# A change to a kernel

A Trainium2 kernel in raw Bass. Each change is traced through the code before it is run; then its result is given, and at the end why.

## The inputs

From the reference program:

~~~python
D_MODEL = 1024
BATCH = 1
SEQ = 256
DEPTH = 2
HEAD_DIM = 64
NA_HEADS = 8
DIFF_HEADS = 4
GQA_Q_HEADS = 8
GQA_KV_HEADS = 2
BRANCH_WIDTH = 512
N_BRANCHES = 3
D_FF = 2816
GRID_W = 64
NA_WIN_ROWS = 8
NA_WIN_COLS = 16
WINDOW = 128
BLOCK = 128
T5_BUCKETS = 32
T5_MAX_DIST = 128
T5_HEADS = DIFF_HEADS + GQA_Q_HEADS
NEG_INF = -1e30
EPS = 1e-6
PROJ_SPLITS = (
    NA_HEADS * HEAD_DIM, NA_HEADS * HEAD_DIM, NA_HEADS * HEAD_DIM,
    DIFF_HEADS * 2 * HEAD_DIM, DIFF_HEADS * 2 * HEAD_DIM, DIFF_HEADS * 2 * HEAD_DIM,
    GQA_Q_HEADS * HEAD_DIM, GQA_KV_HEADS * HEAD_DIM, GQA_KV_HEADS * HEAD_DIM,
)
W_IN_COLS = sum(PROJ_SPLITS)
PROJ_OFFSETS = tuple(sum(PROJ_SPLITS[:i + 1]) for i in range(len(PROJ_SPLITS) - 1))
DEPTH_2 = 1
CTX_LEN = 256
ATTN_HEADS = 8
ATTN_KV_HEADS = 2
GQA_GROUP = ATTN_HEADS // ATTN_KV_HEADS
RET_HEADS = 4
RET_QK_DIM = 64
RET_V_DIM = 128
ATTN_WIDTH = ATTN_HEADS * HEAD_DIM
RET_WIDTH = RET_HEADS * RET_V_DIM
PROJ_DIM = sum(PROJ_SIZES)
def setup_inputs(seed=0):
    out = dict(first_inputs(seed))
    for name, value in second_inputs(seed + 1).items():
        if name != "x":
            out[name + "_2"] = value
    return out
def setup_inputs(seed=0):
    import zlib
    import numpy as np
    out = dict(_drawn_inputs(seed))
    spreads = {}
    factors = {'b_gate': 8.0,
     'na_rpb': 3.671,
     'diff_subln_g': 3.543,
     'gqa_sink': 8.0,
     'b_ada_2': 5.007,
     'norm1_g_2': 3.627,
     'attn_q_norm_2': 8.0,
     'attn_k_norm_2': 8.0,
     'ret_gn_g_2': 5.542,
     'ret_gn_b_2': 8.0,
     'norm2_g_2': 3.077,
     'moe_b_grp_2': 8.0,
     'moe_b_exp_2': 7.673}
    for name, (base, spread) in spreads.items():
        noise = np.random.default_rng([zlib.crc32(name.encode()), seed]).standard_normal(out[name].shape)
        drawn = base * np.exp(spread * noise) if base else spread * noise
        out[name] = jnp.asarray(drawn.astype(out[name].dtype))
    for name, factor in factors.items():
        out[name] = (out[name] * factor).astype(out[name].dtype)
    return out
~~~

## The kernel

This version passes the check below. Parts that the changes do not touch are left out, as marked.

~~~python
import math
from contextlib import ExitStack
import numpy as np
import concourse.bass as bass
from concourse import mybir
ALU = mybir.AluOpType
ACT = mybir.ActivationFunctionType
F32 = mybir.dt.float32
FR = mybir.dt.float32r
U32 = mybir.dt.uint32
I32 = mybir.dt.int32
AX = mybir.AxisListType
P = 128
T = 256
TT = T // P
D = 1024
KD = D // P
# ... lines 18 to 20 left out
HD = 64
# ... lines 22 to 29 left out
SLOTS = 64
QUAD = 4
BLOCKS = -(-((T * TOP_K + EXPERTS * (SLOTS - 1)) // SLOTS) // QUAD) * QUAD
# ... lines 33 to 36 left out
ZONE = 4 * (2304 + 22 * 256 + 12 * 256 + 16 * 256 + 3072 + 4608 + 2048 + 1024)
# ... lines 38 to 42 left out
WORK = 4
CONST = {}
# ... lines 45 to 51 left out
CONST_KEPT = CONST_N - 1024
# ... lines 53 to 60 left out
def constants():
    c = np.zeros((P, CONST_N + 3 * P), np.float32)
    def put(name, a):
        at, n = CONST[name]
# ... lines 65 to 73 left out
    row, col = (t // 64).astype(np.float32), (t % 64).astype(np.float32)
# ... lines 75 to 189 left out
class Turns:
    def __init__(self):
        self.n = 0
    def bank(self):
        return WORK + self.n % WORK
# ... lines 195 to 197 left out
def build(nc, I, out):
    ctx = ExitStack()
    with ctx:
        def sb(name, shape, dt=F32):
            return ctx.enter_context(nc.sbuf_tensor(name, shape, dt))
        def ev(name):
            return ctx.enter_context(nc.semaphore(name))
        ps = ctx.enter_context(nc.psum_tensor("ps", [P, 8, 512], F32))
# ... lines 206 to 210 left out
        xT = sb("xT", [P, KD, T])
        mT = sb("mT", [P, KD, T])
        rs = sb("rs", [P, T])
        rstd = sb("rstd", [P, T])
        rstd_of = sb("rstd_of", [P, TT])
        C = sb("C", [P, CONST_KEPT])
        ones = sb("ones", [P, P])
        vec = sb("vec", [P, 256])
        eps = sb("eps", [P, 1])
# ... lines 220 to 222 left out
        sm = sb("sm", [P, 4, 2])
# ... lines 224 to 227 left out
        lamt = sb("lamt", [P, 8])
# ... lines 229 to 262 left out
        V, QK, yT, gT, Z, T5, S, PT, hh = zone(
            ("V", [P, TT, 1152], F32), ("QK", [P, 22, T], F32), ("yT", [P, 12, T], F32), ("gT", [P, 16, T], F32),
            ("Z", [P, NA_H, 6 * 64], F32), ("T5", [P, 12, 3 * P], F32), ("S", [P, 4, 2 * T], F32),
            ("PT", [P, 2, 2 * T], F32), ("hh", [P, KD, T], FR))
# ... lines 267 to 272 left out
        hT = zone(("gap", [P, ZONE // 4], F32), ("hT", [P, KD, T], F32))[1]
        h2h, h2l, XT, Sel, Sel_a, SelW, SelW_a, SelT, sgE, hidE, hidT, yS, \
            place, slot, blocks, scan, first, ring_zone = zone(
            ("h2h", [P, TT, D], FR), ("h2l", [P, TT, D], FR), ("XT", [P, 2, KD, QUAD * SLOTS], F32),
            ("Sel", [P, TT, 2 * P], FR), ("Sel_a", [P, TT, 2 * P], F32), ("SelW", [P, 2, TT, P], F32),
            ("SelW_a", [P, TT, P], F32), ("SelT", [P, 2, T], F32),
            ("sgE", [P, 512], F32), ("hidE", [P, 512], F32), ("hidT", [P, HIDDEN, P], F32), ("yS", [P, D], F32),
# ... lines 280 to 284 left out
        xtok = flat(mT[:, :, :]).rearrange("p (a n) -> p a n", a=TT)
        ctok = flat(gT[:, 0:8, :]).rearrange("p (a n) -> p a n", a=TT)
        otok = flat(mT[:, :, :]).rearrange("p (a n) -> p a n", a=TT)
# ... lines 288 to 303 left out
        tmpD = flat(mT[:, :, :])[:, 0:512]
        earlier, slot_no = moe_const[:, 0:P], moe_const[:, P:3 * P]
        def by_part(a, j):
            at = (j % 2) * 64
            return a[:, j // 2, :].rearrange("p (k m) -> p k m", k=KD)[:, :, at:at + 64]
        def const(name, rows=P):
            at, n = CONST[name]
            return C[0:rows, at:at + n]
        def col(name, k=0):
            return vec[:, VEC[name][0] + k:VEC[name][0] + k + 1]
        def cols(name):
# ... lines 315 to 320 stand in the diff
        t5_rep = nc.dram_tensor("t5_rep", (12, P, 512), F32, kind="Internal").ap()
        def load_na(queue, l):
            for half in range(2):
                first = l * NA_H * NA_SHIFTS * NA_ROW + (1 - half) * P + NA_SHIFTS - 1
                for h in range(NA_H):
                    src = bass.AP(tensor=na_rep.tensor, offset=first + h * NA_SHIFTS * NA_ROW,
# ... lines 327 to 329 left out
        mod_scr = nc.dram_tensor("mod_scr", (D,), F32, kind="Internal").ap()
# ... lines 331 to 343 left out
        sum_ready = ev("sum_of_squares_ready")
        part_ready = ev("partial_sums_ready")
# ... lines 346 to 351 left out
        sq_ready = ev("squares_ready")
# ... lines 353 to 413 left out
        selw_ready = ev("weighted_selection_ready")
        route_a = ev("route_arg")
        route_e = ev("route_exp")
        route = ev("route_ready")
        last_ready = ev("last_results_ready")
        last_norm = ev("last_norm_factor_ready")
# ... lines 420 to 426 stand in the diff
        ada_loaded = [ev(f"ada_loaded{i}") for i in range(2)]
        ada_used = ev("ada_used")
        plan = stream_plan()
        split_at = [i for i, piece in enumerate(plan) if piece[0] in SPLIT]
        split_no = {i: n for n, i in enumerate(split_at)}
        plain_no = {i: n for n, i in enumerate(i for i in range(len(plan)) if i not in split_no)}
# ... lines 433 to 435 left out
        def piece_place(i):
# ... lines 437 to 443 left out
            else:
                tile = (hl_place[:, :], flat(mT[:, :, :]), flat(hT[:, :, :]))[n - RING_OVER - RING_ZONE]
# ... lines 446 to 453 left out
        def piece_source(kind, key, c, half):
            if kind == "ffn_down":
                w = I["ffn_w_down"][key[0], key[1]]
                at = (2 * c + half) * P
                return w[at:at + P, :].rearrange("(k p) n -> p k n", p=P)
            if kind == "w_branch":
                return I["w_branch"][key, c // 4].rearrange("(k p) n -> p k n", p=P)[:, :, (c % 4) * 256:(c % 4 + 1) * 256]
            if kind in ("ffn_gate", "ffn_up"):
                w = I["ffn_w_gate" if kind == "ffn_gate" else "ffn_w_up"][key[0], key[1]]
            elif kind in ("moe_gate", "moe_up"):
                w = I["moe_w_gate_2" if kind == "moe_gate" else "moe_w_up_2"][0, bass.ds(key, 1)]
                return w.rearrange("o (p k) n -> p (o k) n", k=KD)[:, 4 * c:4 * c + 4, :]
            elif kind == "moe_down":
                w = I["moe_w_down_2"][0, bass.ds(key, 1)]
                return w.rearrange("o (p k) n -> p (o k) n", k=HIDDEN)[:, 2 * c:2 * c + 2, :]
            else:
                w = {"w_in": I["w_in"], "w_gate": I["w_gate"], "w_o": I["w_o"],
                     "w_in2": I["w_in_2"], "w_out2": I["w_out_2"]}[kind][key]
            return w.rearrange("(k p) n -> p k n", p=P)[:, 4 * half:4 * half + 4, c * 256:(c + 1) * 256]
        @block.sync
        def _(sp):
            due = Due()
            sp.dma_start(C[:, 0:P], I["consts"][:, 0:P]).then_inc(first_loads, 16)
            sp.dma_start(xtok, I["x"][0].rearrange("(a p) n -> p a n", p=P)).then_inc(xload, 16)
            sp.dma_start(vrow[0:48, 0, :], I["norm_g"].rearrange("l i (k p) -> (l i k) p", p=P)).then_inc(first_loads, 16)
            def spread(dst, src, n):
                row = bass.AP(tensor=src.tensor, offset=0, ap=[[0, P], [1, n]])
                sp.dma_start(dst, row).then_inc(loads, 16)
            def later_loads():
                sp.dma_start(C[:, P:CONST_KEPT], I["consts"][:, P:CONST_KEPT]).then_inc(loads, 16)
                sp.dma_start(PT[0:12, 1, :], I["consts"][0:12, CONST_KEPT + 512:CONST_N]).then_inc(loads, 16)
                sp.dma_start(bucket, I["consts"][0:32, CONST_KEPT:CONST_KEPT + 512]).then_inc(loads, 16)
                sp.dma_start(table[:, :], I["rel_bias_table"]).then_inc(loads, 16)
                spread(sink[:, :], I["gqa_sink"], 16)
                spread(lamrow, I["diff_lambda"], 512)
                spread(dec[:, 0:4], I["ret_decay_fwd_2"], 4)
                spread(dec[:, 4:8], I["ret_decay_bwd_2"], 4)
                spread(rb[:, 0:4], I["moe_b_grp_2"], 4)
                spread(rb[:, 8:40], I["moe_b_exp_2"], 32)
                sp.dma_start(WR[:, :, 0:4], I["moe_w_grp_2"][0].rearrange("(k p) n -> p k n", p=P)).then_inc(loads, 16)
                sp.dma_start(WR[:, :, 8:40], I["moe_w_exp_2"][0].rearrange("(k p) n -> p k n", p=P)).then_inc(loads, 16)
            def load_ada(u):
# ... lines 496 to 501 left out
                w = I["w_ada_2"][0].rearrange("(k p) n -> p k n", p=P)
                for half in range(2):
                    sp.dma_start(ada_w[ada_buffer(u)][:, half, :].rearrange("p (k n) -> p k n", k=4),
                                 w[:, 4 * half:4 * half + 4, u * 256:(u + 1) * 256])\
                        .then_inc(ada_loaded[ada_buffer(u)], 16)
            def first_experts(pieces):
                for n in pieces:
                    if n == RING_RAW:
# ... lines 510 to 515 stand in the diff
                        sp.wait_ge(x_turned, 1)
                    if n < RING_RAW:
                        last = max(moe_at - RAW + (slot - moe_at) % RAW for slot in (2 * n, 2 * n + 1))
                        sp.wait_ge(plain_used, plain_no[last] + 1)
                    kind, e, c, half = plan[moe_at + n]
                    src = piece_source(kind, e, c, half)
                    tile, loaded, _ = piece_place(moe_at + n)
                    sp.dma_start(tile.rearrange("p (k n) -> p k n", k=src.shape[1]), src).then_inc(loaded, 16)
            def stream(first, last):
                expert = {}
                for i in range(first, last):
# ... lines 527 to 549 left out
                    if plan[i] == ("w_in2", 0, CHUNK[ORDER[0]], 0):
                        sp.dma_start(moe_const[:, :], I["consts"][:, CONST_MOE:]).then_inc(moe_load, 16)
# ... lines 552 to 557 left out
                    if plan[i] == ("ffn_gate", (1, 1), 3, 0):
                        sp.dma_start(ctok, I["ctx_2"][0].rearrange("(a p) n -> p a n", p=P)).then_inc(cload, 16)
# ... lines 560 to 564 left out
            def repeat_rows(scratch, rows, n):
                return bass.AP(tensor=scratch.tensor, offset=0, ap=[[n, rows.shape[0]], [0, rows.shape[1]], [1, n]])
            def load_t5():
                sp.wait_ge(repeated, 32)
                sp.wait_ge(setup, 2)
                src = bass.AP(tensor=t5_rep.tensor, offset=P - 1, ap=[[511, P], [P * 512, 12], [1, 3 * P]])
# ... lines 571 to 575 left out
            sp.dma_start(pads, I["na_rpb"][:, :, 4:11, :]).then_inc(pad_load, 16)
# ... lines 577 to 597 left out
            for j in (0, 2, 1, 3):
                tt, q = j // 2, j % 2
                if tt == 0:
                    sp.wait_ge(otile, due(otile))
                else:
                    sp.wait_ge(otile_act, due(otile_act))
                sp.dma_start(out[0, tt * P:(tt + 1) * P, q * 512:(q + 1) * 512],
                                        otok[:, tt, q * 512:(q + 1) * 512]).then_inc(stored, 16)
            sp.wait_ge(stored, due(stored, 64))
        @block.tensor
        def _(pe):
# ... lines 609 to 611 left out
            def mm(o, lhsT, rhs, start, stop, then=None, **kw):
                ins = nc.tensor.matmul(o, lhsT, rhs, start=start, stop=stop, skip_group_check=True, **kw)
                if then is not None:
                    ins.then_inc(then, 1)
                elif st["pairs"]:
                    ins.then_inc(pair_used, st["pairs"])
                    st["pairs"] = 0
                elif st["ada"]:
                    ins.then_inc(ada_used, st["ada"])
                    st["ada"] = 0
                elif st["plain"]:
                    ins.then_inc(plain_used, st["plain"])
                    st["plain"] = 0
                return ins
            def keep_busy(bank, n):
                for _ in range(n):
                    mm(bank[:, 0:P], ones[:, :], ones[:, :], True, True)
# ... lines 629 to 632 left out
            def begin():
                if turns.n >= WORK:
                    pe.wait_ge(work_free, turns.n - WORK + 1)
# ... lines 636 to 653 left out
            def at(w, a, n=P):
# ... lines 655 to 675 left out
            def squares_by_strip():
                for k in range(KD):
                    if k % 2 == 0:
                        pe.wait_ge(sq_ready, due(sq_ready))
                    at = k % 4 * 32
                    mm(ps[at:at + 32, 0, 0:T], ones[:, 0:32], mT[:, k, :], k < 4, k >= 4,
                       then=sum_ready if k == KD - 1 else None)
            def squares_of_strips():
                pe.wait_ge(part_ready, due(part_ready))
# ... lines 685 to 717 left out
            def late_vectors():
# ... lines 719 to 721 left out
                nc.tensor.transpose(bank[:, 128:128 + VEC_B], vrow[0:VEC_B, 1, :],
                                    ident[0:VEC_B, 0:VEC_B]).then_inc(work_ready, 1)
# ... lines 724 to 776 left out
            nc.tensor.transpose(bank[:, 0:48], vrow[0:48, 0, :], ident[0:48, 0:48]).then_inc(work_ready, 1)
# ... lines 778 to 790 left out
            for l in range(DEPTH):
# ... lines 792 to 852 left out
                for s in range(MIX_STEPS):
# ... lines 854 to 903 left out
                    if s == NORM_SUMS:
                        pe.wait_ge(sq_ready, due(sq_ready))
# ... lines 906 to 951 left out
            def block_sums(bank):
                for k in range(KD):
                    if k % 2 == 0:
                        pe.wait_ge(sq_ready, due(sq_ready))
# ... lines 956 to 959 left out
            def side(kind, piece):
                n = 512 if piece in (0, 1, 4, 5) else 256
                if kind == "ss":
                    pe.wait_ge(sq_ready, due(sq_ready))
# ... lines 964 to 1051 left out
            def group_squares():
                bank = begin()
                for h in range(4):
                    if h % 2 == 0:
                        pe.wait_ge(sq_ready, due(sq_ready))
# ... lines 1057 to 1067 left out
            def logits_and_squares(b):
# ... lines 1069 to 1072 left out
                for k in (2 * b, 2 * b + 1):
                    at = k % 2 * 64
                    mm(ps[at:at + 64, 0, 0:T], WG[:, k, :], xT[:, k, :], k < 2, k >= KD - 2,
                       then=lg_ready if k == KD - 1 else None)
                pe.wait_ge(sq_ready, due(sq_ready))
                for k in (2 * b, 2 * b + 1):
                    at = k % 4 * 32
# ... lines 1080 to 1106 left out
            pe.wait_ge(part_ready, due(part_ready))
            for tt in range(TT):
                mm(ps[:, 1, tt:tt + 1], rs[:, tt * P:(tt + 1) * P], ones[:, 0:1], tt == 0, tt == 1,
                   then=sum_ready if tt else None)
# ... lines 1111 to 1115 left out
            for j in range(4):
                bank = begin()
                for f in range(4):
                    k = (j % 2) * 4 + f
                    ins = nc.tensor.transpose(bank[:, f * P:(f + 1) * P], hT[:, k, (j // 2) * P:(j // 2 + 1) * P], ident)
# ... lines 1121 to 1123 left out
            keep_busy(ps[:, WORK - 1, :], BUSY["route"])
# ... lines 1125 to 1128 left out
            mm(bank[:, n:3 * n], ones[:, :], flat(chosen[:, :, :]), False, False)
            mm(bank[:, 2 * n:3 * n], ones[:, :], chosen[:, 0, :], False, True, then=work_ready)
            turns.step()
            def gather(quad):
                if quad == 0:
                    keep_busy(ps[:, WORK - 1, :], BUSY["select"])
# ... lines 1135 to 1146 left out
            def turn_selection(pair):
                pe.wait_ge(selw_ready, pair // 2 + 1)
                bank = begin()
                for tt in range(TT):
                    ins = nc.tensor.transpose(bank[:, tt * P:(tt + 1) * P], SelW[:, pair % 2, tt, :], ident)
# ... lines 1152 to 1159 left out
            def hidden_product(kind, pair, x_idx=None):
                bank = begin()
                for j in range(2):
                    w = [take(kind) for e in range(2)]
                    for i in range(4):
                        k = 4 * j + i
                        for e in range(2):
                            if x_idx is not None and k % 2 + e == 0:
                                dve_did(x_idx - 3 + k // 2)
                            at = (pair % 2 * 2 + e) * SLOTS
                            mm(bank[e * SLOTS:(e + 1) * SLOTS, :], XT[:, pair // 2 % 2, k, at:at + SLOTS],
# ... lines 1171 to 1174 left out
            def turn_hidden():
                bank = begin()
                for c in range(HIDDEN):
                    ins = nc.tensor.transpose(bank[:, c * P:(c + 1) * P], hidE[:, c * P:(c + 1) * P], ident)
                ins.then_inc(work_ready, 1)
                return turns.step()
            def down_product():
# ... lines 1182 to 1185 left out
                for j in range(2):
                    w = [take("moe_down") for e in range(2)]
                    for c in (2 * j, 2 * j + 1):
                        for half in range(2):
                            at = (c % 2) * D + half * 512
                            for e in range(2):
                                mm(bank[half][e * SLOTS:(e + 1) * SLOTS, :], hidT[:, c, e * SLOTS:(e + 1) * SLOTS],
                                   w[e][:, at:at + 512], c == 0, c == HIDDEN - 1,
# ... lines 1194 to 1215 left out
                        turn_selection(pair + 1)
                    dve_did(t_idx)
                    y_idx = down_product()
                dve_did(y_idx)
                scatter(last // 2 - 1, 0, KD)
            experts(0, COMMON)
# ... lines 1222 to 1251 stand in the diff
            due = Due()
            turns = Turns()
            st = {"split": 0, "used": 0}
            def look():
                act.wait_ge(work_ready, turns.n + 1)
                return ps[:, turns.bank(), :]
            def halves(free=0, ahead=PAIRS - 1):
                while may_split(st["split"], st["used"], free, ahead):
# ... lines 1260 to 1265 left out
                    nc.scalar.activation(high, W[:, i % RAW, :], ACT.Copy).then_inc(high_ready, 1)
# ... lines 1267 to 1270 left out
            def round_and_square(gain, early=False, mixed=False):
                for b in range(4):
                    act.wait_ge(x_tiles, due(x_tiles))
                    for k in (2 * b, 2 * b + 1):
                        nc.scalar.activation(hh[:, k, :], xT[:, k, :], ACT.Copy, scale=gain(k)).then_inc(norm_h, 1)
# ... lines 1276 to 1283 left out
                for b in range(4):
                    nc.scalar.activation(mT[:, 2 * b:2 * b + 2, :], xT[:, 2 * b:2 * b + 2, :], ACT.Square)\
                        .then_inc(sq_ready, 1)
            def strips_out():
                act.wait_ge(sum_ready, due(sum_ready))
                nc.scalar.activation(rs[:, :], ps[:, 0, 0:T], ACT.Copy).then_inc(part_ready, 1)
            def root():
                act.wait_ge(sum_ready, due(sum_ready))
                nc.scalar.activation(rs[:, :], ps[:, 1, 0:T], ACT.Sqrt, bias=eps[:, :], scale=1.0 / (32 * D))\
                    .then_inc(rms, 1)
            def split_to(n):
                while st["split"] < n:
# ... lines 1296 to 1299 left out
                    nc.scalar.activation(high, W[:, i % RAW, :], ACT.Copy).then_inc(high_ready, 1)
                    st["split"] += 1
            def context_root():
                act.wait_ge(cload, 16)
                for tt in range(TT):
                    nc.scalar.activation(cT[:, 4 * tt:4 * tt + 4, :], ctok[:, tt, :].rearrange("p (a n) -> p a n", a=4),
                                         ACT.Square, accum_out=es[:, 0, tt:tt + 1]).then_inc(ctx_sums, 1)
                act.wait_ge(ctx_sums, TT)
                nc.scalar.activation(rc[:, 0, :], es[:, 0, :], ACT.Sqrt, bias=eps[:, :], scale=1.0 / D)\
                    .then_inc(ctx_root, 1)
            def round_context():
                for b in range(4):
                    act.wait_ge(work_free, turns.n + 1)
                    nc.scalar.activation(hc_h[:, 2 * b:2 * b + 2, :], cT[:, 2 * b:2 * b + 2, :], ACT.Copy)\
                        .then_inc(ctx_high, 1)
                    turns.step()
            def block_squares():
                nc.scalar.activation(rt[:, 2, 1:2], eps[:, :], ACT.Sqrt)
                for b in range(4):
                    act.wait_ge(x_tiles, due(x_tiles))
                    for k in (2 * b, 2 * b + 1):
                        nc.scalar.activation(nT[:, k, :], xT[:, k, :], ACT.Square, scale=col("final_g", k))
                    nc.scalar.activation(mT[:, 2 * b:2 * b + 2, :], xT[:, 2 * b:2 * b + 2, :], ACT.Square)\
                        .then_inc(sq_ready, 1)
                turns.step()
            def block_roots():
                bank = look()
                nc.scalar.activation(rstd[:, :], bank[:, T:2 * T], ACT.Sqrt, bias=eps_sq[:, :], scale=1.0 / (32 * D))\
                    .then_inc(rms, 1)
                nc.scalar.activation(rs[:, :], bank[:, 0:T], ACT.Sqrt, bias=eps[:, :], scale=1.0 / (32 * D))\
                    .then_inc(res_root, 1)
                turns.step()
            def round_modulated():
                for k in range(KD):
                    act.wait_ge(h_plain, due(h_plain))
                    nc.scalar.activation(hh[:, k, :], nT[:, k, :], ACT.Identity, bias=MOD[:, k, 0:1])\
                        .then_inc(norm_h, 1)
            def set_up():
                act.wait_ge(setup, due(setup, 2))
                nc.scalar.activation(lamt[:, 4:8], lamt[:, 0:4], ACT.Exp)
                nc.scalar.activation(dect[:, :], dect[:, :], ACT.Exp).then_inc(act_setup, 1)
                act.wait_ge(act_setup, due(act_setup))
                nc.scalar.activation(lf[:, :], dect[:, :], ACT.Ln, bias=1.0).then_inc(act_setup, 1)
# ... lines 1343 to 1373 left out
            def rows(tile, at, n, src):
                act.dma_start(vrow[at:at + n, tile, :], src).then_inc(loads, 16)
            rows(0, 48, 8, I["final_g"].rearrange("(k p) -> k p", p=P))
            rows(0, 56, 48, I["b_gate"].rearrange("l (k p) -> (l k) p", p=P))
            rows(0, 104, 2, I["diff_subln_g"])
            for half in range(2):
                act.dma_start(vrow[106:107, 0, half * 64:half * 64 + 64], I["attn_q_norm_2"]).then_inc(loads, 16)
                act.dma_start(vrow[107:108, 0, half * 64:half * 64 + 64], I["attn_k_norm_2"]).then_inc(loads, 16)
# ... lines 1382 to 1390 left out
            for l in range(DEPTH):
# ... lines 1392 to 1402 left out
                for s in range(MIX_STEPS):
                    if s < 24:
# ... lines 1405 to 1407 left out
                        if s >= 16:
                            h = s - 16
                            for q in range(TT):
                                nc.scalar.activation(es[:, b, q:q + 1], sink[:, l * 8 + h:l * 8 + h + 1], ACT.Exp,
                                                     bias=nm[:, b, q:q + 1])
                        for q in range(TT):
                            ins = nc.scalar.activation(S[:, b, q * T:(q + 1) * T], S[:, b, q * T:(q + 1) * T], ACT.Exp,
                                                       bias=nm[:, b, q:q + 1], accum_out=sm[:, b, q:q + 1])
                        ins.then_inc(exps, 1)
                        if s % 2 == 1:
                            act.wait_ge(gate_scaled, due(gate_scaled))
                            for f in range(2):
                                t = s - 1 + f
                                g = gT[:, (t // 8 % 2) * 8 + t % 8, :]
                                ins = nc.scalar.activation(g, g, ACT.Tanh, bias=bgh[:, l * 24 + t:l * 24 + t + 1],
                                                           scale=0.5)
                            ins.then_inc(gate_ready, 1)
                    if s == NORM_SUMS:
                        act.wait_ge(pv_free, 12 * l + 8)
                        nc.scalar.activation(QK[:, 0:4, :], yT[:, 4:8, :], ACT.Square).then_inc(sq_ready, 1)
                    if turned_head(s) is not None:
                        act.wait_ge(turned, due(turned))
                        nc.scalar.activation(PT[:, turned_head(s) % 2, :], ps[:, TURN_BANK, :], ACT.Copy)\
                            .then_inc(pt_ready, 1)
                    if s == NORM_SUMS:
                        act.wait_ge(dn_sums, due(dn_sums))
                        nc.scalar.activation(QK[:, 5, :], ps[:, PV_BANK, 0:T], ACT.Sqrt, bias=eps[:, :],
                                             scale=1.0 / P).then_inc(dn_root, 1)
                    j = merged_tile(s)
                    if j is not None and j >= 16:
                        act.wait_ge(m_ready, due(m_ready))
                        nc.scalar.activation(mix_h[:, j - 16, :], mT[:, j - 16, :], ACT.Copy).then_inc(mix_high, 1)
                    if s in MIX_SPLITS:
                        used(1, ahead=0)
                round_and_square(lambda k: col("norm_g", l * 24 + 16 + k), mixed=True)
# ... lines 1443 to 1448 left out
            def square(piece):
                n = 512 if piece in (0, 1) else 256
                evac_wait(idx[piece])
                nc.scalar.activation(S[:, piece % 2, 0:n], raw[:, piece, 0:n], ACT.Square).then_inc(sq_ready, 1)
            def side(kind, piece):
                if kind == "ss":
                    n = 512 if piece in (0, 1) else 256
                    bank = look()
                    nc.scalar.activation(PT[:, piece % 2, 0:n], bank[:, 0:n], ACT.Sqrt, bias=eps[:, :],
                                                 scale=1.0 / HD).then_inc(rms, 1)
                turns.step()
            def decay(h):
# ... lines 1461 to 1463 left out
                nc.scalar.activation(ctxd, dist, ACT.Exp, bias=lf256[:, h:h + 1], scale=lf[:, h:h + 1])
                nc.scalar.activation(tmpD.rearrange("p (a t) -> p a t", a=2), dist, ACT.Exp,
                                     bias=lf256[:, 4 + h:5 + h], scale=dect[:, 4 + h:5 + h])
                nc.scalar.activation(own, own, ACT.Exp).then_inc(dexp, 1)
            for p, g in enumerate(ORDER):
                if g >= 11:
                    bank = look()
                    nc.scalar.activation(S[:, TANH_AT[g], :], bank[:, 0:512], ACT.Tanh, scale=0.5)\
# ... lines 1472 to 1485 left out
            for s in range(19):
                if s < 16:
                    b = s % 4
                    act.wait_ge(smax, due(smax))
                    nc.scalar.activation(S[:, b, :], ps[:, 2 + s % 2, :], ACT.Exp, bias=nm[:, b, 0:1],
                                         accum_out=sm[:, b, 0:1]).then_inc(exps, 1)
                    turns.step()
                if 0 <= s - 1 < 16:
                    b = (s - 1) % 4
                    act.wait_ge(rc_ready, due(rc_ready))
                    nc.scalar.activation(S[:, b, :], S[:, b, :], ACT.Copy, scale=rc[:, b, 0:1]).then_inc(p_ready, 1)
# ... lines 1497 to 1501 left out
            nc.scalar.activation(rt[:, 2, 1:2], eps[:, :], ACT.Sqrt)
            for j in range(2):
                act.wait_ge(work_free, turns.n - 1 + j)
                nc.scalar.activation(mT[:, 4 + 2 * j:6 + 2 * j, :], mT[:, 2 * j:2 * j + 2, :], ACT.Square).then_inc(sq_ready, 1)
            bank = look()
            nc.scalar.activation(S[:, 0, 0:T], bank[:, 0:T], ACT.Sqrt, bias=eps[:, :], scale=1.0 / P).then_inc(rms, 1)
            turns.step(5)
            def scaled_x(k):
                nc.scalar.activation(hT[:, k, :], xT[:, k, :], ACT.Copy, scale=G1[:, 2, k:k + 1]).then_inc(h_ready, 1)
            for b in range(4):
                act.wait_ge(x2_ready, b + 1)
                nc.scalar.activation(mT[:, 2 * b:2 * b + 2, :], xT[:, 2 * b:2 * b + 2, :], ACT.Square)\
                    .then_inc(sq_ready, 1)
# ... lines 1515 to 1517 left out
            act.wait_ge(sum_ready, due(sum_ready))
            nc.scalar.activation(rs[:, :], ps[:, WORK + (turns.n + 3) % WORK, 0:T], ACT.Copy).then_inc(part_ready, 1)
            scaled_x(6)
            scaled_x(7)
            act.wait_ge(sum_ready, due(sum_ready))
            nc.scalar.activation(rstd_of[:, :], ps[:, 1, 0:TT], ACT.Sqrt, bias=eps[:, :],
                                 scale=1.0 / (32 * D)).then_inc(rms, 1)
            act.wait_ge(rtok_ready, 1)
            for j in range(4):
                bank = look()
                nc.scalar.activation(by_part(h2h, j), bank.rearrange("p (m k) -> p k m", k=KD), ACT.Copy,
                                     scale=rtok[:, j // 2:j // 2 + 1]).then_inc(norm_h, 1)
# ... lines 1530 to 1533 left out
            def experts(first, last):
                turns.step(4)
                for pair in range(first // 2, last // 2):
                    more = pair + 1 < last // 2
                    bank = look()
                    nc.scalar.activation(sgE[:, :], bank, ACT.Silu).then_inc(sg_ready, 1)
                    turns.step(3)
                    turns.step(pair == first // 2)
                    if more and pair % 2 == 1:
                        turns.step(4)
                    if more:
                        turns.step()
                    turns.step(2)
            experts(0, COMMON)
            act.wait_ge(table_ready, 1)
# ... lines 1549 to 1567 stand in the diff
            due = Due()
            turns = Turns()
            st = {"split": 0, "used": 0}
            v = nc.vector
            def take():
                dve.wait_ge(work_ready, turns.n + 1)
# ... lines 1574 to 1593 left out
            def low(k, gain):
                dve.wait_ge(norm_h, due(norm_h))
                v.scalar_tensor_tensor(out=hl[:, k, :], in0=xT[:, k, :], scalar=gain(k), in1=hh[:, k, :].bitcast(F32),
                                       op0=ALU.mult, op1=ALU.subtract).then_inc(h_ready, 1)
            def update(b, scale):
                dve.wait_ge(acc_ready, due(acc_ready))
                x2 = flat(xT[:, 2 * b:2 * b + 2, :])
                v.scalar_tensor_tensor(out=x2, in0=ps[:, b, :], scalar=scale, in1=x2,
                                       op0=ALU.mult, op1=ALU.add).then_inc(x_tiles, 1)
            def update_and_split(scale, gain):
                update(0, scale)
                update(1, scale)
                low(0, gain)
                low(1, gain)
                update(2, scale)
                low(2, gain)
                low(3, gain)
                update(3, scale)
                for k in range(4, KD):
                    low(k, gain)
            def update_mixed(scale, gain):
                for b in range(4):
                    update(b, scale)
# ... lines 1617 to 1622 left out
            def mixed_low(k):
                dve.wait_ge(mix_high, due(mix_high))
                v.tensor_tensor(mix_l[:, k, :], mT[:, k, :], mix_h[:, k, :].bitcast(F32), ALU.subtract)\
                    .then_inc(mix_low, 1)
            def norm_factor():
                dve.wait_ge(rms, due(rms))
                v.reciprocal(rstd[:, :], rs[:, :]).then_inc(rstd_ready, 1)
# ... lines 1630 to 1654 left out
            def modulate_context():
# ... lines 1656 to 1671 left out
                v.tensor_copy(rt[:, 1, 0:1], eps[:, :]).then_inc(lrow_ready, 1)
            def block_sums():
                bank = take()
                link(v.tensor_copy(rs[:, :], bank[:, 0:T]))
                give(v.scalar_tensor_tensor(out=rstd[:, :], in0=rs[:, :], scalar=EPS, in1=bank[:, T:2 * T],
                                            op0=ALU.mult, op1=ALU.add))
            def modulated():
# ... lines 1679 to 1682 left out
                for k in range(KD + 1):
                    if k < KD:
                        v.scalar_tensor_tensor(out=nT[:, k, :], in0=xT[:, k, :], scalar=G1[:, 0, k:k + 1],
# ... lines 1686 to 1691 left out
            def normed_residual(k):
                if k < 0:
                    dve.wait_ge(res_root, 1)
                    link(v.reciprocal(rs[:, :], rs[:, :]))
# ... lines 1696 to 1698 left out
            def residual(scale, waited=False):
# ... lines 1700 to 1716 left out
            def ada_columns(u):
                bank = take()
                bias = cols("b_ada")[:, 2 * u:2 * u + 2].rearrange("p (a n) -> p a n", n=1).to_broadcast([P, 2, 2])
                give(v.tensor_tensor(MOD[:, 2 * u:2 * u + 2, :], bank[:, 0:4].rearrange("p (a n) -> p a n", n=2),
                                     bias, ALU.add))
            def late_vectors():
# ... lines 1723 to 1726 left out
                for l in range(DEPTH):
                    scale = 1.0 - (0.8 - 0.6 * math.exp(-0.3 * l))
# ... lines 1729 to 1734 left out
                v.tensor_copy(rt[:, 1, 0:1], eps[:, :]).then_inc(t5r, 1)
# ... lines 1736 to 1800 left out
            v.memset(ones[:, :], 1.0).then_inc(setup, 1)
            link(v.memset(padt, 0.0))
            v.memset(eps_sq[:, :], EPS * EPS)
            v.memset(eps[:, :], EPS).then_inc(pad_ready, 1)
# ... lines 1805 to 1810 left out
            for b in range(4):
# ... lines 1812 to 1814 left out
                v.tensor_copy(rt[:, 0, b:b + 1], eps[:, :]).then_inc(x_tiles, 1)
# ... lines 1816 to 1819 left out
            for l in range(DEPTH):
# ... lines 1821 to 1824 left out
                for c in range(15):
# ... lines 1826 to 1836 left out
                    if c in (4, 5, 10, 11):
                        at = (c - 4) * 256 if c < 6 else 512 + (c - 10) * 256
# ... lines 1839 to 1850 left out
                    else:
                        tile = {0: 0, 1: 2, 2: 4, 3: 6, 6: 8, 7: 10, 8: 12, 9: 14, 12: 16, 13: 18}[c]
                        scale = HD ** -0.5 if c in (0, 1, 6, 7, 12, 13) else 1.0
                        give(v.scalar_tensor_tensor(out=QK[:, tile:tile + 2, :], in0=by_two(bank), scalar=scale,
                                                    in1=factor_by_two(), op0=ALU.mult, op1=ALU.mult))
                for s in range(MIX_STEPS):
# ... lines 1857 to 1873 left out
                    if j is not None:
# ... lines 1875 to 1878 left out
                        if branch == 0:
                            v.tensor_tensor(mT[:, i, :], bank[:, 0:T], g, ALU.mult).then_inc(merge_free, 1)
                            dve.wait_ge(merge_free, due(merge_free))
                        else:
                            v.tensor_tensor(rs[:, :], bank[:, 0:T], g, ALU.mult).then_inc(merge_free, 1)
# ... lines 1884 to 1988 left out
            for p, g in enumerate(ORDER):
# ... lines 1990 to 2002 left out
                elif g <= 10:
                    a = 2 if g in (7, 9) else 0
                    at = 0 if g in (7, 8) else 256
# ... lines 2006 to 2020 left out
            for s in range(19):
                if s < 16:
# ... lines 2023 to 2030 left out
                    v.tensor_copy(rt[:, 2, 0:1], eps[:, :]).then_inc(ret_a, 1)
                    if -1 <= s - RESIDUAL_AT - 1 < KD:
                        normed_residual(s - RESIDUAL_AT - 1)
                if 0 <= s - 1 < 16:
                    b = (s - 1) % 4
                    dve.wait_ge(exps, due(exps))
                    v.reciprocal(rc[:, b, 0:1], sm[:, b, 0:1]).then_inc(rc_ready, 1)
# ... lines 2038 to 2048 left out
            for j in range(2):
                v.tensor_copy(flat(mT[:, 2 * j:2 * j + 2, :]), ps[:, j, :]).then_inc(gn_ready, 1)
# ... lines 2051 to 2081 left out
            v.reciprocal(rtok[:, :], rstd_of[:, :]).then_inc(rtok_ready, 1)
# ... lines 2083 to 2165 left out
            def block_table():
# ... lines 2167 to 2191 left out
                row, far_row = rows[:, 0:BLOCKS], rows[:, BLOCKS:2 * BLOCKS]
# ... lines 2193 to 2198 left out
                link(v.scalar_tensor_tensor(out=far_row, in0=row, scalar=float(EXPERTS), in1=far_row,
                                            op0=ALU.is_ge, op1=ALU.mult))
                link(v.scalar_tensor_tensor(out=row, in0=row, scalar=float(EXPERTS), in1=row,
                                            op0=ALU.is_lt, op1=ALU.mult))
                v.tensor_copy(expert_of[:, 63:64], extra_upto[0:1, FIXED - 1:FIXED])
                link(v.tensor_tensor(expert_of[:, 0:BLOCKS], row, far_row, ALU.add))
                v.tensor_copy(rt[:, 3, 0:1], eps[:, :]).then_inc(table_ready, 1)
# ... lines 2206 to 2281 left out
            def experts(first, last):
# ... lines 2283 to 2287 left out
                for pair in range(first // 2, last // 2):
# ... lines 2289 to 2296 left out
                    v.tensor_tensor(hidE[:, :].rearrange("p (k m) -> p m k", k=HIDDEN), by_row(sgE[:, :]),
# ... lines 2298 to 2319 left out
                experts(COMMON, BLOCKS)
            for b in range(4):
                dve.wait_ge(acc_ready, accs + b + 1)
                for f in range(2):
                    k = 2 * b + f
                    ins = v.scalar_tensor_tensor(out=xT[:, k, :], in0=ps[:, b, f * T:(f + 1) * T],
# ... lines 2326 to 2342 stand in the diff
_NAMES = ["x", "w_in", "w_branch", "w_gate", "b_gate", "w_o", "norm_g", "final_g", "ffn_w_gate", "ffn_w_up",
          "ffn_w_down", "na_rpb", "diff_lambda", "diff_subln_g", "gqa_sink", "rel_bias_table", "c_2", "ctx_2",
          "c_ctx_2", "w_ada_2", "b_ada_2", "norm1_g_2", "w_in_2", "attn_q_norm_2", "attn_k_norm_2",
          "ret_decay_fwd_2", "ret_decay_bwd_2", "ret_gn_g_2", "ret_gn_b_2", "w_out_2", "norm2_g_2", "moe_w_grp_2",
          "moe_b_grp_2", "moe_w_exp_2", "moe_b_exp_2", "moe_w_gate_2", "moe_w_up_2", "moe_w_down_2",
          "final_norm_g_2"]
def kernel(**inputs):
# ... lines 2350 to 2358 left out
    out = nc.dram_tensor("out_0_dram", (1, T, D), F32, kind="ExternalOutput").ap()
# ... lines 2360 to 2362 left out
~~~

## The check

Each version is built for the chip and then run in the instruction-level simulator with its race detector on. The run must end, and the outputs must be finite and agree with the reference within bounds. A version can fail by a data race, a semaphore race, a deadlock, NaN or inf, wrong values, a read of memory that it has not written, or a refusal by the build. The simulator fills memory that was never written with NaN and refuses most reads of bytes that still belong to an earlier tile.

## Change 1, to the kernel above

~~~diff
--- before.py
+++ after.py
@@ -315,6 +315,7 @@
             at, n = VEC[name]
             return vec[:, at:at + n]
         ident, anti = const("ident"), const("anti")
+        final_rows = C[:, P:P + D]
         na_scr = nc.dram_tensor("na_scr", (DEPTH * NA_H * NA_ROWS, P), F32, kind="Internal").ap()
         t5_scr = nc.dram_tensor("t5_scr", (12, 512), F32, kind="Internal").ap()
         na_rep = nc.dram_tensor("na_rep", (DEPTH * NA_H, NA_SHIFTS, NA_ROW), F32, kind="Internal").ap()
@@ -420,7 +421,10 @@
         otile = ev("out_tile_ready")
         otile_act = ev("out_tile_of_scalar_ready")
         last_x = ev("last_x_tiles")
-        last_scaled = ev("last_x_scaled")
+        final_load = ev("final_gain_rows_load")
+        square_sums = ev("last_square_sums_ready")
+        row_squares = ev("last_row_squares_ready")
+        gained = ev("last_rows_gained")
         rows_ready = ev("last_rows_ready")
         std_ready = ev("last_root_ready")
         stored = ev("out_stored")
@@ -510,6 +514,8 @@
                         sp.wait_ge(pair_used, len(split_at))
                     if n == RING_OVER:
                         sp.wait_ge(m_ready, 2 * KD + 4)
+                        row = bass.AP(tensor=I["final_norm_g_2"].tensor, offset=0, ap=[[0, P], [1, D]])
+                        sp.dma_start(final_rows, row).then_inc(final_load, 16)
                     if n == RING_OVER + RING_ZONE - 1:
                         sp.wait_ge(lg_ready, 2)
                     if n == RING - 1:
@@ -1222,30 +1228,14 @@
             pe.wait_ge(table_ready, 1)
             with pe.If(pe.value_load(expert_of[0:1, 63:64], min_val=0, max_val=BLOCKS) > COMMON):
                 experts(COMMON, BLOCKS)
-            def last_squares(b):
+            for b in range(4):
                 pe.wait_ge(last_x, b + 1)
-                pe.wait_ge(sq_ready, due(sq_ready))
-                for k in (2 * b, 2 * b + 1):
-                    at = k % 4 * 32
-                    mm(ps[at:at + 32, 0, 0:T], ones[:, 0:32], mT[:, k, :], k < 4, k >= 4,
-                       then=sum_ready if k == KD - 1 else None)
-            def last_rows(b):
-                pe.wait_ge(last_scaled, b + 1)
-                for k in (2 * b, 2 * b + 1):
-                    for tt in range(TT):
+                for tt in range(TT):
+                    for k in (2 * b, 2 * b + 1):
                         ins = nc.tensor.transpose(ps[:, WORK + 2 * tt + k // 4, (k % 4) * P:(k % 4 + 1) * P],
-                                                  hT[:, k, tt * P:(tt + 1) * P], ident)
-                        if k == KD - 1:
-                            ins.then_inc(rows_ready, 1)
-            for b in range(4):
-                last_squares(b)
-                if b < 3:
-                    last_rows(b)
-            pe.wait_ge(part_ready, due(part_ready))
-            for tt in range(TT):
-                mm(ps[:, 1, tt:tt + 1], rs[:, tt * P:(tt + 1) * P], ones[:, 0:1], tt == 0, tt == 1,
-                   then=last_ready if tt else None)
-            last_rows(3)
+                                                  xT[:, k, tt * P:(tt + 1) * P], ident)
+                    if b % 2 == 1:
+                        ins.then_inc(rows_ready, 1)
             assert st["taken"] == len(plan)
         @block.scalar
         def _(act):
@@ -1549,19 +1539,19 @@
             with act.If(act.value_load(expert_of[0:1, 63:64], min_val=0, max_val=BLOCKS) > COMMON):
                 experts(COMMON, BLOCKS)
             nc.scalar.activation(lamt[:, 4:5], eps[:, :], ACT.Sqrt)
-            for b in range(4):
-                act.wait_ge(last_x, b + 1)
-                nc.scalar.activation(mT[:, 2 * b:2 * b + 2, :], xT[:, 2 * b:2 * b + 2, :], ACT.Square)\
-                    .then_inc(sq_ready, 1)
-            act.wait_ge(sum_ready, due(sum_ready))
-            nc.scalar.activation(rs[:, :], ps[:, 0, 0:T], ACT.Copy).then_inc(part_ready, 1)
-            act.wait_ge(last_ready, 1)
-            nc.scalar.activation(rstd_of[:, :], ps[:, 1, 0:TT], ACT.Sqrt, bias=eps[:, :], scale=1.0 / (32 * D))\
+            for half in range(2):
+                for tt in range(TT):
+                    act.wait_ge(rows_ready, 2 * half + tt + 1)
+                    nc.scalar.activation(sgE[:, :], ps[:, WORK + 2 * tt + half, :], ACT.Square,
+                                         accum_out=sm[:, 2 * half + tt, 0:1]).then_inc(row_squares, 1)
+                    act.wait_ge(row_squares, 2 * half + tt + 1)
+            act.wait_ge(square_sums, 1)
+            nc.scalar.activation(rstd_of[:, :], rstd_of[:, :], ACT.Sqrt, bias=eps[:, :], scale=1.0 / D)\
                 .then_inc(std_ready, 1)
-            act.wait_ge(rows_ready, 2)
             act.wait_ge(last_norm, 1)
             for q in range(2):
-                nc.scalar.activation(otok[:, 1, q * 512:(q + 1) * 512], ps[:, WORK + 2 + q, :], ACT.Copy,
+                act.wait_ge(gained, q + 1)
+                nc.scalar.activation(otok[:, 1, q * 512:(q + 1) * 512], otok[:, 1, q * 512:(q + 1) * 512], ACT.Copy,
                                      scale=lamt[:, 1:2]).then_inc(otile_act, 1)
         @block.vector
         def _(dve):
@@ -2326,17 +2316,20 @@
                                                  scalar=MOD[:, 40 + k, 0:1], in1=xT[:, k, :],
                                                  op0=ALU.mult, op1=ALU.add)
                 ins.then_inc(last_x, 1)
-                dve.wait_ge(last_x, b + 1)
-                for k in (2 * b, 2 * b + 1):
-                    ins = v.tensor_scalar(hT[:, k, :], xT[:, k, :], col("final2", k), None, ALU.mult)
-                ins.then_inc(last_scaled, 1)
+            dve.wait_ge(final_load, 16)
+            for q in range(2):
+                dve.wait_ge(rows_ready, 2 * q + 2)
+                v.tensor_tensor(otok[:, 1, q * 512:(q + 1) * 512], ps[:, WORK + 2 + q, :],
+                                final_rows[:, q * 512:(q + 1) * 512], ALU.mult).then_inc(gained, 1)
+            dve.wait_ge(row_squares, 4)
+            v.tensor_tensor(rstd_of[:, :], sm[:, 0:2, 0], sm[:, 2:4, 0], ALU.add).then_inc(square_sums, 1)
             dve.wait_ge(std_ready, 1)
             v.reciprocal(lamt[:, 0:TT], rstd_of[:, :]).then_inc(last_norm, 1)
-            dve.wait_ge(rows_ready, 2)
             dve.wait_ge(last_norm, 1)
             for q in range(2):
-                v.tensor_scalar(otok[:, 0, q * 512:(q + 1) * 512], ps[:, WORK + q, :], lamt[:, 0:1], None, ALU.mult)\
-                    .then_inc(otile, 1)
+                v.scalar_tensor_tensor(out=otok[:, 0, q * 512:(q + 1) * 512], in0=ps[:, WORK + q, :],
+                                       scalar=lamt[:, 0:1], in1=final_rows[:, q * 512:(q + 1) * 512],
+                                       op0=ALU.mult, op1=ALU.mult).then_inc(otile, 1)
         @block.gpsimd
         def _(pool):
             pass
~~~

### Trace

1. The diff, hunk by hunk.
   - `final_rows = C[:, P:P + D]`: a name for columns 128 to 1151 of the constants tile.
   - Semaphores: `last_scaled` goes; `final_load`, `square_sums`, `row_squares` and `gained` come, a net of three.
   - Sync: a broadcast DMA of `final_norm_g_2` into `final_rows` at `n == RING_OVER`, after `m_ready` reaches 20.
   - PE: the last square sums and the `hT` transposes go; `xT` is transposed into banks 4 to 7, with four increments of `rows_ready`.
   - ACT: four `Square` reads of banks 4, 6, 5, 7 into `sgE` with sums into `sm`; a root on `rstd_of`; a scaling of `otok[:, 1]` in place.
   - DVE: `otok[:, 1]` from banks 6 and 7 times the gain; the sum of `sm`; the reciprocal; `otok[:, 0]` from banks 4 and 5.

2. Does every bank hold its columns? The bank is `WORK + 2 * tt + k // 4` with `WORK = 4`. At b=0 (k=0,1), tt=0 writes bank 4 columns 0 to 255 and tt=1 writes bank 6. At b=1, k=2,3 fill columns 256 to 511 of the same banks. At b=2 and b=3, banks 5 and 7 are filled. Token half tt and model half k//4 therefore agree with `otok[:, tt, q * 512:...]`.

3. `rows_ready` counts: the increment stands under `if b % 2 == 1`, inside the tt loop. b=1 gives 1 (bank 4) and 2 (bank 6); b=3 gives 3 (bank 5) and 4 (bank 7). PE matmuls complete in program order by the Trainium skill's tensor engine page, so the increment on the last transpose covers the earlier ones. ACT waits `2 * half + tt + 1`: 1 for bank 4, 2 for bank 6, 3 for bank 5, 4 for bank 7. DVE waits `2 * q + 2`: 2 for bank 6, 4 for bank 7. The counts fit.

4. Is `xT` ready, and are the banks free? `pe.wait_ge(last_x, b + 1)` follows the second of DVE's two updates. DVE reaches these after `acc_ready`, hence after the expert work. The old PE block wrote the same four banks and waited on `last_scaled`, itself behind the same `last_x`. PE's last `dve_did(y_idx)` covers DVE's evacuation, and ACT's Silu fed the hidden product through `sg_ready`. Nothing printed is still reading.

5. Is PE writing a bank that is being read? During b=2 and b=3 PE writes only banks 5 and 7. ACT at counts 1 and 2 reads banks 4 and 6, and DVE at count 2 reads bank 6. Bank 5 is read after 3 and bank 7 after 4. No write meets a read.

6. Arithmetic: slot `sm[:, 2 * half + tt, 0:1]` gives slots 0,1 for half 0 and 2,3 for half 1. `sm[:, 0:2, 0] + sm[:, 2:4, 0]` adds the halves per tt, shape [128, 2] as `rstd_of`. The old scale `1.0 / (32 * D)` counted 32 repeated rows of ones per strip; direct sums need `1.0 / D`. The gain stays outside the mean, as before. Values agree.

7. Scratch reuse: four squares write `sgE` in turn, each followed by `act.wait_ge(row_squares, 2 * half + tt + 1)`, values 1, 2, 3, 4. The old readers of `sgE` were the DVE products, earlier in DVE order than `last_x`, which `rows_ready` follows. `sm` was last read in the second block's attention. The root waits `square_sums`, the reciprocal waits `std_ready`, and ACT's use of `lamt[:, 1:2]` waits `last_norm`.

8. Does the in-place scaling of `otok[:, 1]` race? DVE writes column half q with `.then_inc(gained, 1)`, and ACT waits `q + 1`. The store waits `otile_act`. `otok[:, 0]` is written by DVE alone and stored after `otile`. `mT` also carried weight pieces, but those were consumed before the final accumulators were ready. Closed.

9. Operands: each new DVE instruction has one PSUM tensor and one SBUF tensor, within the limit of one PSUM input. Both outputs are fp32 in SBUF, and the transposes have fp32 `xT` and an fp32 identity. All are legal.

10. Counters left behind: the removed waits on `sq_ready`, `sum_ready` and `part_ready` go with their increments. PE's `ps[:, 1, 0:2]` product and `last_ready` go together with ACT's `wait_ge(last_ready, 1)`. No wait is stranded. The old tail's PE use of `rs` disappears too.

11. Are columns 128 to 1151 of `C` dead when the gain lands? `ident` is at the front, since the first load is `C[:, 0:P]` and PE uses it at once. The MoE's `earlier` and `slot_no` come from `moe_const`. `m_ready` at 2*8+4 lies past both first layers, in the second block. The decay reads of `dist` precede its retention. The layout of `CONST`, and whether the routing lines read `const(...)`, are left out; no fault can be shown. The width of `C`, `CONST_N - 1024`, is also left out. The DMA's source has the pattern of `spread`, and DVE waits `final_load` at 16 before its first read.

12. Who else reads banks 6 and 7? DVE's first product reads `ps[:, WORK + 2 + q, :]` at q=0, bank 6, after `dve.wait_ge(rows_ready, 2)`. ACT at half=0, tt=1 reads `ps[:, WORK + 2 * tt + half, :]`, also bank 6, after the same count 2. Does anything order them? ACT waits only on `rows_ready` and its own `row_squares`. DVE waits on `final_load` and `rows_ready`; its wait `row_squares, 4` stands after both products. Nothing orders the pair.

13. The same at bank 7: DVE at q=1 waits for 4, and ACT at half=1, tt=1 waits for 4. Before that, DVE has the 512-column product on bank 6 and ACT the 512-column square on bank 5. Both then turn to bank 7, with nothing keeping them apart. All 128 partitions are touched by each, so every quadrant is shared.

14. Is a read beside a read harmless? The Trainium skill's PSUM page says it is not: a ScalarE read and a VectorE read of one bank and quadrant raise `PSUM_COLLISION`, and the readers may get wrong data. The old tail gave DVE banks 4 and 5 and ACT banks 6 and 7. The page does not say whether a simulator flags two reads, so this remains the uncertain point.

15. Do banks 4 and 5 collide as well? DVE's final reads wait `last_norm`, which follows `std_ready`, `square_sums` and `row_squares` at 4. All ACT squares have completed by then. Closed.

16. Weighing: values, counts, scratch and stores hold. The unseen constants layout is a risk without a shown fault. The one fault in the printed lines is the unordered pair on bank 6 and again on bank 7, a PSUM bank conflict between ACT and DVE. It is met before any output is stored. The forecast is a data race of the bank kind, with considerable doubt because both accesses are reads.

Verdict before the run: it fails with a data race (chance of passing: 45 in 100).

### Result

The version failed with a data race.

~~~text
PsumBankConflict: PSUM bank conflict (core 0): Activation READ(ps) and the earlier DVE READ(ps) both use PSUM bank 6, partitions 0-31, and nothing orders them: the earlier instruction is DVE instruction #2000 and engine Activation is only synchronized with DVE instructions through #1995.
Prior Instruction I-22971 : DVE TensorTensor wait:S[last_rows_ready]>=2 out=[dt.float32@mT_set+1024:[[2048, 128], [1, 512]]] in=[dt.float32@ps_set+3072:[[4096, 128], [1, 512]], dt.float32@C_set+128:[[1612, 128], [1, 512]]] op=AluOpType.mult  update:S[last_rows_gained]++1
Current Instruction I-18953 : ACT Activation wait:S[last_rows_ready]>=2 out=[dt.float32@sgE_set:[[512, 128], [1, 512]], dt.float32@sm_set+2:[[8, 128], [1, 1]]] in=[dt.float32@ps_set+3072:[[4096, 128], [1, 512]], 0, 1, 0] func=ActivationFunctionType.Square  update:S[last_row_squares_ready]++1
~~~

## Trying a fix

Steps 12 to 14 found it: DVE #2000 is the `gained` product on bank 6, and the ACT `Square` into `sm_set+2` reads it too, both behind `last_rows_ready` at 2. Bank 7 repeats this at 4. Each product must also wait for its bank's square.

~~~diff
--- before.py
+++ after.py
@@ -2320,4 +2320,5 @@
             for q in range(2):
                 dve.wait_ge(rows_ready, 2 * q + 2)
+                dve.wait_ge(row_squares, 2 * q + 2)
                 v.tensor_tensor(otok[:, 1, q * 512:(q + 1) * 512], ps[:, WORK + 2 + q, :],
                                 final_rows[:, q * 512:(q + 1) * 512], ALU.mult).then_inc(gained, 1)
~~~

ACT squares banks 4, 6, 5 and 7, so `row_squares` at 2 ends bank 6 and at 4 ends bank 7. ACT waits for nothing from DVE before those counts, so no cycle arises. The message's row of 1612 elements for `C` holds columns 128 to 1151. Unseen constants there, or the untested root, scaling and stores, could still hide a fault, but the printed order supports passing. Chance of passing: 90 in 100.

The patched version passed the check.

The run confirms that the pairs on banks 6 and 7 are now ordered and that values and stores pass; the patched version was not run on a chip. The patch cures the fault. DVE's product on bank 6 can no longer overlap ACT's square of bank 4, nor the product on bank 7 the square of bank 5; the product on bank 6 may still overlap the square of bank 5. The kept `rows_ready` wait adds nothing. The forecast's "ACT waits for nothing from DVE" is false: the squares wait, through PE, for `last_x`, which DVE raises before its products.

## Why change 1 failed

The rule is the message's, and the Trainium skill's PSUM page states it too: two engines on one bank and quadrant collide, reads against reads included, with error 1004 and mostly wrong data. Before the change DVE read banks 4 and 5 and ACT banks 6 and 7, so on account of these banks the lines needed no wait between ACT and DVE. A chip is exposed whenever the two reads overlap.

The trace in hindsight. Steps 12 to 14 decided it, with the right pair, bank and counts. Step 5 holds: "No write meets a read" speaks only of writes, and the question of two readers was left until step 12. Step 9 is false in one detail: the new sum of `sm[:, 0:2, 0]` and `sm[:, 2:4, 0]` has two SBUF inputs and none in PSUM, though it still keeps the limit of one PSUM input. The result settles step 14's doubt: the checker flags two reads. Step 11 rested on the left-out layout of `CONST`; the patched version keeps `final_rows` and passes, so the simulator found no fault there. Step 4 rested partly on left-out lines as well.

To carry over. When a change lets a second engine read a PSUM bank in the same quadrant, look for a chain of waits, direct or through another engine, that puts one reader after the other; a shared wait on the producer's count does not order them.
